# A change to a kernel

A Trainium2 kernel in raw Bass. Each change is traced through the code before it is run; then its result is given, and at the end why.

## The inputs

From the reference program:

~~~python
D_MODEL = 1024
BATCH = 1
SEQ = 512
DEPTH = 1
HEAD_DIM = 64
MOBA_HEADS = 8
MOBA_BLOCK = 256
MOBA_TOPK = 3
SWA_Q_HEADS = 8
SWA_KV_HEADS = 2
SWA_WINDOW = 128
N_REL_BUCKETS = 32
REL_MAX_DISTANCE = 2048
D_FF = 4 * D_MODEL
Q_CHUNK = 128
NORM_EPS = 1e-6
MOBA_WIDTH = MOBA_HEADS * HEAD_DIM
SWA_Q_WIDTH = SWA_Q_HEADS * HEAD_DIM
SWA_KV_WIDTH = SWA_KV_HEADS * HEAD_DIM
N_ATTN_HEADS = MOBA_HEADS + SWA_Q_HEADS
IN_WIDTH = 3 * MOBA_WIDTH + SWA_Q_WIDTH + 2 * SWA_KV_WIDTH + 2 * D_MODEL
kernel_name = "hybrid_moba_swa_gated_block"
_drawn_inputs = setup_inputs
def setup_inputs(seed: int = 0) -> dict:
    key = jax.random.key(seed)
    ks = jax.random.split(key, 20)
    f32 = jnp.float32
    nrm = lambda k, shape, s: jax.random.normal(k, shape, f32) * s
    return {
        "x": nrm(ks[0], (BATCH, SEQ, D_MODEL), 1.0),
        "rel_bias": nrm(ks[1], (N_REL_BUCKETS, N_ATTN_HEADS), 0.5),
        "g_mix": 1.0 + nrm(ks[2], (DEPTH, D_MODEL), 0.02),
        "w_in": nrm(ks[3], (DEPTH, D_MODEL, IN_WIDTH), D_MODEL ** -0.5),
        "b_gate": nrm(ks[4], (DEPTH, 2 * D_MODEL), 0.02),
        "q_norm_a": 1.0 + nrm(ks[5], (DEPTH, HEAD_DIM), 0.02),
        "k_norm_a": 1.0 + nrm(ks[6], (DEPTH, HEAD_DIM), 0.02),
        "q_norm_b": 1.0 + nrm(ks[7], (DEPTH, HEAD_DIM), 0.02),
        "k_norm_b": 1.0 + nrm(ks[8], (DEPTH, HEAD_DIM), 0.02),
        "sinks": nrm(ks[9], (DEPTH, SWA_Q_HEADS), 0.5),
        "w_branch_a": nrm(ks[10], (DEPTH, MOBA_WIDTH, D_MODEL), MOBA_WIDTH ** -0.5),
        "w_branch_b": nrm(ks[11], (DEPTH, SWA_Q_WIDTH, D_MODEL), SWA_Q_WIDTH ** -0.5),
        "w_out": nrm(ks[12], (DEPTH, D_MODEL, D_MODEL), D_MODEL ** -0.5),
        "g_ffn": 1.0 + nrm(ks[13], (DEPTH, D_MODEL), 0.02),
        "w_ff1": nrm(ks[14], (DEPTH, D_MODEL, D_FF), D_MODEL ** -0.5),
        "w_ff2": nrm(ks[15], (DEPTH, D_FF, D_MODEL), D_FF ** -0.5),
    }
def setup_inputs(seed=0):
    import zlib
    import numpy as np
    out = dict(_drawn_inputs(seed))
    spreads = {}
    factors = {'g_mix': 8.0,
     'b_gate': 8.0,
     'q_norm_a': 8.0,
     'k_norm_a': 8.0,
     'q_norm_b': 8.0,
     'k_norm_b': 8.0,
     'sinks': 29.841,
     'g_ffn': 8.669}
    for name, (base, spread) in spreads.items():
        noise = np.random.default_rng([zlib.crc32(name.encode()), seed]).standard_normal(out[name].shape)
        drawn = base * np.exp(spread * noise) if base else spread * noise
        out[name] = __import__('jax').numpy.asarray(drawn.astype(out[name].dtype))
    for name, factor in factors.items():
        out[name] = (out[name] * factor).astype(out[name].dtype)
    return out
~~~

## The kernel

This version passes the check below. Parts that the changes do not touch are left out, as marked.

~~~python
import numpy as np
import concourse.bass as bass
from concourse import mybir
from contextlib import ExitStack
D, S, HD, DFF = 1024, 512, 64, 4096
P = 128
KT = D // P
QT = S // P
NBUCKET, MAXDIST, WINDOW = 32, 2048, 128
EPS = 1e-6
MASK = -1e30
NH = 16
KV_B, V_B = 0, 5
N_QKV, N_GATE, N_BRANCH, N_OUT = 18, 16, 8, 8
G_GATE = N_QKV
G_BRANCH = G_GATE + N_GATE
G_OUT = G_BRANCH + N_BRANCH
G_FF = G_OUT + N_OUT
CHUNKS = 4
PER_CHUNK = 16
N_SLABS = G_FF + CHUNKS * PER_CHUNK
RAW, WS = 4, 2
FIRST = 2
N_REST = KT // FIRST - 1
WARM_UP = 10
QKV_KIND = ["k", "q", "q", "q", "q", "v"] + ["k", "q"] * 4 + ["v"] * 4
QKV_TILE = [0, 1, 2, 3, 4, 0] + [5, 9, 6, 10, 7, 11, 8, 12] + [1, 2, 3, 4]
Y_B, Y_A = 1, 9
C_MIX, C_FFN, C_BGATE, C_NORM, C_SINK, N_PAR = 0, 8, 16, 32, 36, 44
T_A, T_B, N_TAB = 0, 640, 1024
P_BASE = [0, 128, 384, 768]
def norm_column(slab):
    return C_NORM + (0 if slab < V_B else 2) + (QKV_KIND[slab] == "q")
def build(nc, x_t, slabs, params, table, onehot, tab_dram, out):
    F32, R = mybir.dt.float32, mybir.dt.float32r
    ALU, ACT = mybir.AluOpType, mybir.ActivationFunctionType
    ctx = ExitStack()
    with ctx:
        def sb(name, shape, dt):
            return ctx.enter_context(nc.sbuf_tensor(name, shape, dt))
        def sem(name):
            return ctx.enter_context(nc.semaphore(name))
        w_raw = sb("w_raw", [P, RAW, D], F32)
        w_hi, w_lo = sb("w_hi", [P, WS, D], R), sb("w_lo", [P, WS, D], R)
        x_hi, x_lo = sb("x_hi", [P, KT, S], R), sb("x_lo", [P, KT, S], R)
        qk_hi, qk_lo = sb("qk_hi", [P, 13, S], R), sb("qk_lo", [P, 13, S], R)
        even, odd = qk_hi, qk_lo
        k_lo = sb("k_lo", [P, 5, S], R)
        v_parts = sb("v_parts", [P, 5, QT, 4, HD], R)
        store = sb("store", [P, 16, S], F32)
        pt_hi, pt_lo = sb("pt_hi", [P, QT, S], R), sb("pt_lo", [P, QT, S], R)
        y_both = sb("y_both", [P, S], F32)
        probs = sb("probs", [P, 1280], F32)
        bias_m = sb("bias_m", [P, 2, S], F32)
# ... lines 55 to 61 left out
        bank = [ctx.enter_context(nc.psum_tensor(f"bank{i}", [P, 512], F32)) for i in range(8)]
# ... lines 63 to 65 left out
        r_root, r_root_sq = store[:, 6, :], store[:, 10, :]
        sq, mean_sq, root, root_sq, fix, pre = (store[:, j, :] for j in (14, 15, 8, 7, 9, 13))
        sq_hi, sq_lo = pt_hi[:, 0, :], pt_lo[:, 0, :]
        pre_v = store[:, 10, :]
        tab = bias_m[0:NH, :, :].rearrange("p a n -> p (a n)")
        hot = probs[0:NBUCKET + 1, 0:N_TAB]
        tabw = probs[0:NBUCKET + 1, N_TAB:N_TAB + NH]
        tmp_a, tmp_b = probs[:, 0:S], probs[:, S:2 * S]
        arrived = [sem(f"slab_arrived{i}") for i in range(RAW)]
        x_arrived = [sem(f"x_arrived{i}") for i in range(KT)]
        par_arrived = sem("par_arrived")
        tab_arrived = sem("tab_arrived")
        tab_stored = sem("tab_stored")
        bias_arrived = [sem("bias_arrived0"), sem("bias_arrived1")]
        out_stored = sem("out_stored")
        const_ready, ident_ready = sem("const_ready"), sem("ident_ready")
        par_ready = sem("par_ready")
        w_hi_ready, w_lo_ready = sem("w_hi_ready"), sem("w_lo_ready")
        slab_done = sem("slab_done")
        acc_read = sem("acc_read")
        x_hi_ready, x_lo_ready = sem("x_hi_ready"), sem("x_lo_ready")
        xsq_ready, xsum_ready = sem("xsq_ready"), sem("xsum_ready")
        first_arrived = [sem("first_arrived0"), sem("first_arrived1")]
        first_ready = sem("first_ready")
        rest_ready = sem("rest_ready")
        ms_done, ms_ready, r_root_ready, r_ready = (sem(n) for n in ("ms_done", "ms_ready", "r_root_ready", "r_ready"))
        tab_done, tab_copied = sem("tab_done"), sem("tab_copied")
        pre_ready, pre_v_ready = sem("pre_ready"), sem("pre_v_ready")
        sq_ready, ss_done, ss_read = sem("sq_ready"), sem("ss_done"), sem("ss_read")
        sq_lo_ready = sem("sq_lo_ready")
        root_ready, fix_ready = sem("root_ready"), sem("fix_ready")
        qk_hi_ready, qk_lo_ready = sem("qk_hi_ready"), sem("qk_lo_ready")
        k_twice_ready = sem("k_twice_ready")
        vt_done, v_hi_ready, v_lo_ready = sem("vt_done"), sem("v_hi_ready"), sem("v_lo_ready")
        scores_done, max_ready, neg_ready = sem("scores_done"), sem("max_ready"), sem("neg_ready")
        exp_ready, sink_ready = sem("exp_ready"), sem("sink_ready")
        den_ready, rec_ready, probs_ready = sem("den_ready"), sem("rec_ready"), sem("probs_ready")
        pt_done, pt_hi_ready, pt_lo_ready = sem("pt_done"), sem("pt_hi_ready"), sem("pt_lo_ready")
        pv_done, y_part_ready, y_sum_ready = sem("pv_done"), sem("y_part_ready"), sem("y_sum_ready")
        y_hi_ready, y_lo_ready = sem("y_hi_ready"), sem("y_lo_ready")
        gate_ready = sem("gate_ready")
        part_ready, m_ready = sem("part_ready"), sem("m_ready")
        m_hi_ready, m_lo_ready = sem("m_hi_ready"), sem("m_lo_ready")
        x2_arrived = [sem(f"x2_arrived{i}") for i in range(KT)]
        x1_hi_ready, x1_lo_ready = sem("x1_hi_ready"), sem("x1_lo_ready")
        x1sq_ready, x1sum_ready = sem("x1sq_ready"), sem("x1sum_ready")
        ms2_done, ms2_ready, r2_ready = sem("ms2_done"), sem("ms2_ready"), sem("r2_ready")
        relu_ready, u_hi_ready, u_lo_ready = sem("relu_ready"), sem("u_hi_ready"), sem("u_lo_ready")
        scaled_ready, rest_sum_ready = sem("scaled_ready"), sem("rest_sum_ready")
        out_ready = sem("out_ready")
        half_done = sem("half_done")
        def qk_count(slab):
            return sum(kind != "v" for kind in QKV_KIND[:slab])
        def v_count(slab):
            return sum(kind == "v" for kind in QKV_KIND[:slab])
        def read(g):
            return g - N_QKV + 1
        def acc(g):
            return bank[{3: 5, 4: 6}.get(g, g % 3)]
        N_QK, N_V = qk_count(N_QKV), v_count(N_QKV)
        def key_tiles(i, qt):
            return QT - 1 - qt, min(2, qt + 1) if i < 8 else qt + 1
        def order(i, qt):
            return QT * i + (QT - 1 - qt)
        HALVES = [(3, 2), (1, 0)]
        EVEN, ODD = slice(0, HD), slice(HD, P)
        def k_tile(t):
            return t - 4 if t else 0
        def y_tile(i):
            return (Y_B + i // 2) if i < 8 else (Y_A + i // 2 - 4)
        def y_part(i):
            return store[0:HD, 15, :] if i < NH - 2 else bias_m[0:HD, 0, :]
        def y_rows(i):
            return slice(HD * (i % 2), HD * (i % 2) + HD)
        HALF_TOKENS = [slice(0, S // 2), slice(S // 2, S)]
        block = ctx.enter_context(nc.Block())
        @block.sync
        def _(sp):
            def load_slab(g):
                if g >= RAW:
                    if g < RAW + 2:
                        sp.wait_ge(first_ready, g - RAW + 1)
                    if g > RAW:
                        sp.wait_ge(w_lo_ready, g - RAW)
                    else:
                        sp.wait_ge(rest_ready, N_REST)
                sp.dma_start(w_raw[:, g % RAW, :], slabs[g]).then_inc(arrived[g % RAW], 16)
            def load_first(g):
                sp.dma_start(w_raw[:, g, 0:FIRST * P], slabs[g][:, 0:FIRST * P]).then_inc(first_arrived[g], 16)
            def load_rest(g):
                sp.dma_start(w_raw[:, g, FIRST * P:D], slabs[g][:, FIRST * P:D]).then_inc(arrived[g], 16)
            def load_bias(i):
                if i >= 2:
                    sp.wait_ge(max_ready, QT * (i - 1))
                else:
                    sp.wait_ge(tab_stored, 16)
                at, n = (T_B, 2 * P) if i < 8 else (T_A, S)
                src = bass.AP(tensor=tab_dram.tensor, offset=i * N_TAB + at, ap=[[1, P], [1, n]])
                sp.dma_start(bias_m[:, i % 2, 0:n], src).then_inc(bias_arrived[i % 2], 16)
# ... lines 165 to 175 left out
            for g in range(2, G_FF):
# ... lines 177 to 179 left out
                if g == 16:
                    load_bias(0)
                    load_bias(1)
                if 2 <= g - 22 < NH:
                    load_bias(g - 22)
                if G_BRANCH + 6 <= g < G_OUT + 6:
# ... lines 186 to 188 left out
                load_slab(g)
            with sp.Fori(0, CHUNKS) as c:
                for k in range(PER_CHUNK):
                    g = sp.snap(c * PER_CHUNK + (G_FF + k))
                    sp.wait_ge(w_lo_ready, c * PER_CHUNK + (G_FF + k - RAW))
                    sp.dma_start(w_raw[:, (G_FF + k) % RAW, :],
                                 slabs[bass.ds(g, 1)].rearrange("a p n -> (a p) n")
                                 ).then_inc(arrived[(G_FF + k) % RAW], 16)
            for n in range(KT - 1):
                sp.wait_ge(out_ready, n + 1)
                sp.dma_start(out[n], store[:, 8 + n, :]).then_inc(out_stored, 16)
            for h, part in enumerate(HALF_TOKENS):
                sp.wait_ge(out_ready, KT + h)
                sp.dma_start(out[KT - 1][:, part], store[:, 8 + KT - 1, part]).then_inc(out_stored, 16)
            sp.wait_ge(out_stored, 16 * (KT + 1))
        @block.gpsimd
        def _(pool):
            pool.memset(ident[:, :], 0.0).then_inc(ident_ready, 1)
            pool.wait_ge(ident_ready, 1)
            pool.affine_select(out=ident[:, :], in_=ident[:, :], compare_op=ALU.not_equal, fill=1.0,
                               base=0, pattern=[[-1, P]], channel_multiplier=1).then_inc(ident_ready, 1)
            def split_lo(g, count):
                pool.wait_ge(w_hi_ready, count)
                pool.tensor_tensor(w_lo[:, g % WS, :], w_raw[:, g % RAW, :],
                                   w_hi[:, g % WS, :].bitcast(F32), ALU.subtract).then_inc(w_lo_ready, 1)
            for g in range(2):
                pool.wait_ge(w_hi_ready, 2 * g + 2)
                for k in range(FIRST, KT, FIRST):
                    part = slice(P * k, P * (k + FIRST))
                    pool.tensor_tensor(w_lo[:, g, part], w_raw[:, g, part], w_hi[:, g, part].bitcast(F32),
                                       ALU.subtract).then_inc(w_lo_ready if g and k + FIRST == KT else rest_ready, 1)
            with pool.Fori(0, (N_SLABS - 2) // RAW) as c:
                for k in range(RAW):
                    split_lo(2 + k, c * RAW + (2 + k + 3))
        @block.scalar
        def _(act):
            def split_hi(g, c=None):
                at = 0 if c is None else c * PER_CHUNK
                act.wait_ge(arrived[g % RAW], 16 * (g // RAW + 1) + (0 if c is None else c * (16 * PER_CHUNK // RAW)))
                if g >= WS:
                    act.wait_ge(slab_done, at + (g - WS + 1))
                act.activation(w_hi[:, g % WS, :], w_raw[:, g % RAW, :], ACT.Copy).then_inc(w_hi_ready, 1)
            def hi_part(g, part, loaded):
                act.wait_ge(loaded, 16)
                act.activation(w_hi[:, g, part], w_raw[:, g, part], ACT.Copy).then_inc(w_hi_ready, 1)
            act.preload_act_table_set("natural_log_exp_and_others")
            act.wait_ge(par_arrived, 16)
            for k in range(KT):
                if k == 1:
                    hi_part(0, slice(0, FIRST * P), first_arrived[0])
                if k == 2:
                    hi_part(0, slice(FIRST * P, D), arrived[0])
                act.wait_ge(x_arrived[k], 16)
                act.activation(x_hi[:, k, :], store[:, k, :], ACT.Copy,
                               scale=par[:, C_MIX + k:C_MIX + k + 1]).then_inc(x_hi_ready, 1)
            hi_part(1, slice(0, FIRST * P), first_arrived[1])
            hi_part(1, slice(FIRST * P, D), arrived[1])
            for k in range(KT):
                if k == 3:
                    split_hi(2)
# ... lines 249 to 251 left out
            def qkv_square(g):
                if QKV_KIND[g] != "v":
                    n = qk_count(g)
                    act.wait_ge(slab_done, g + 1)
                    if n:
                        act.wait_ge(sq_lo_ready, n)
                        act.wait_ge(ss_done, n)
                    act.activation(sq_hi, acc(g)[:, :], ACT.Square).then_inc(sq_ready, 1)
                    act.activation(sq, acc(g)[:, :], ACT.Square).then_inc(sq_ready, 1)
            def power(out_, square, in_, ready, count):
                act.activation(out_, in_, ACT.Ln).then_inc(ready, 1)
                act.wait_ge(ready, count - 2)
                act.activation(out_, out_, ACT.Exp, scale=-0.5).then_inc(ready, 1)
                act.wait_ge(ready, count - 1)
                act.activation(square, out_, ACT.Square).then_inc(ready, 1)
            def qkv_hi(g):
                t = QKV_TILE[g]
                if QKV_KIND[g] != "v":
                    act.wait_ge(pre_ready, qk_count(g) + 1)
                    act.activation(even[EVEN, t, :], pre[EVEN, :], ACT.Copy)
                    act.activation(odd[ODD, t, :], pre[ODD, :], ACT.Copy).then_inc(qk_hi_ready, 1)
                else:
                    act.wait_ge(vt_done, v_count(g) + 1)
                    act.activation(v_parts[:, t, :, 0::2, :],
                                   bank[5][:, :].rearrange("p (t e d) -> p t e d", t=QT, e=2),
                                   ACT.Copy).then_inc(v_hi_ready, 1)
            def qkv_root(g):
                if QKV_KIND[g] != "v":
                    n = qk_count(g)
                    act.wait_ge(ss_read, n + 1)
                    if n:
                        act.wait_ge(fix_ready, 2 * n)
                    power(root, root_sq, mean_sq, root_ready, 3 * n + 3)
            for g in range(N_QKV):
                if g and QKV_KIND[g - 1] == "v":
                    qkv_hi(g - 1)
                if g == 1:
# ... lines 289 to 301 left out
                if g == 4:
                    act.wait_ge(ms_ready, 1)
                    power(r_root, r_root_sq, r_inv_sq, r_root_ready, 3)
                if g and QKV_KIND[g - 1] != "v":
                    qkv_hi(g - 1)
                if g:
                    qkv_root(g)
            def exps(i, half):
                act.wait_ge(neg_ready, 2 * i + half + 1)
                for qt in HALVES[half]:
                    n = P * key_tiles(i, qt)[1]
                    s = probs[:, P_BASE[qt]:P_BASE[qt] + n]
                    act.activation(s, s, ACT.Exp, bias=neg[:, qt:qt + 1],
                                   accum_out=den[:, qt:qt + 1]).then_inc(exp_ready, 1)
                if i < 8:
                    a = HALVES[half][1]
                    act.activation(sink_e[:, a:a + 2], neg[:, a:a + 2], ACT.Exp,
                                   bias=par[:, C_SINK + i:C_SINK + i + 1]).then_inc(sink_ready, 1)
            def probs_t_hi(i, qt):
                n = order(i, qt)
                k0, nk = key_tiles(i, qt)
                act.wait_ge(pt_done, n + 1)
                act.activation(pt_hi[:, k0:k0 + nk, P * qt:P * qt + P],
                               bank[6 - n % 2][:, 0:P * nk].rearrange("p (k q) -> p k q", k=nk),
                               ACT.Copy).then_inc(pt_hi_ready, 1)
            def gate(n):
                for j in (n, 8 + n):
                    act.wait_ge(acc_read, read(G_GATE + j))
                    act.activation(store[:, j, :], store[:, j, :], ACT.Sigmoid,
                                   bias=par[:, C_BGATE + j:C_BGATE + j + 1]).then_inc(gate_ready, 1)
            def y_hi(i):
                act.wait_ge(y_sum_ready, i + 1)
                act.activation(qk_hi[:, y_tile(i), :], y_both[:, :], ACT.Copy).then_inc(y_hi_ready, 1)
            exps(0, 0)
            qkv_hi(N_QKV - 1)
            exps(0, 1)
            for i in range(NH):
                probs_t_hi(i, 3)
                probs_t_hi(i, 2)
                split_hi(G_GATE + 2 + i)
                if i + 1 < NH:
                    exps(i + 1, 0)
                probs_t_hi(i, 1)
                probs_t_hi(i, 0)
                if i and i % 2 == 0:
                    y_hi(i - 1)
                if i + 1 < NH:
                    exps(i + 1, 1)
                else:
# ... lines 351 to 353 left out
                act.activation(y_part(i), bank[7][HD:P, :], ACT.Copy).then_inc(y_part_ready, 1)
            y_hi(NH - 1)
            for n in range(N_BRANCH):
                split_hi(G_BRANCH + n + 2)
# ... lines 358 to 370 left out
            def up(j, c, last=False):
                g = G_FF + j
                at = c * PER_CHUNK
                act.wait_ge(slab_done, at + (g + 1))
                act.activation(tmp_a, bank[g % 2][:, :], ACT.Relu).then_inc(relu_ready, 1)
                if isinstance(c, int):
                    split_hi(g + 2 + c * PER_CHUNK)
                else:
                    split_hi(g + 2, c)
                act.wait_ge(acc_read, at + read(g))
                act.activation(x_hi[:, j, :], tmp_b, ACT.Copy).then_inc(u_hi_ready, 1)
            act.wait_ge(x1sum_ready, N_OUT - 1)
            with act.Fori(0, CHUNKS - 1) as c:
                for j in range(8):
                    up(j, c)
# ... lines 386 to 389 left out
            for n in range(6):
                split_hi(N_SLABS - 8 + n + 2)
        @block.vector
        def _(dve):
# ... lines 394 to 404 left out
            def split_first(g):
                part = slice(0, FIRST * P)
                dve.wait_ge(w_hi_ready, 2 * g + 1)
                dve.tensor_tensor(w_lo[:, g, part], w_raw[:, g, part], w_hi[:, g, part].bitcast(F32),
                                  ALU.subtract).then_inc(first_ready, 1)
            for k in range(KT):
                if k == 1:
                    split_first(0)
                dve.wait_ge(x_hi_ready, k + 1)
                dve.scalar_tensor_tensor(out=x_lo[:, k, :], in0=store[:, k, :],
                                         scalar=par[:, C_MIX + k:C_MIX + k + 1],
                                         in1=x_hi[:, k, :].bitcast(F32), op0=ALU.mult,
                                         op1=ALU.subtract).then_inc(x_lo_ready, 1)
            split_first(1)
            for k in range(1, KT):
# ... lines 420 to 423 left out
            def refine(out_, root_, square, x, ready, count):
                dve.scalar_tensor_tensor(out=out_, in0=square, scalar=-0.5, in1=x, op0=ALU.mult,
                                         op1=ALU.mult).then_inc(ready, 1)
                dve.wait_ge(ready, count - 1)
                dve.scalar_tensor_tensor(out=out_, in0=out_, scalar=1.5, in1=root_, op0=ALU.add,
                                         op1=ALU.mult).then_inc(ready, 1)
            def qk_split_squares(g):
                if QKV_KIND[g] != "v":
                    n = qk_count(g)
                    dve.wait_ge(sq_ready, 2 * n + 2)
                    if n:
                        dve.wait_ge(ss_done, n)
                    dve.tensor_tensor(sq_lo, sq, sq_hi.bitcast(F32), ALU.subtract).then_inc(sq_lo_ready, 1)
            def qk_mean(g):
                if QKV_KIND[g] != "v":
                    n = qk_count(g)
                    dve.wait_ge(ss_done, n + 1)
                    if n == 0:
                        dve.wait_ge(ms_done, 1)
                        dve.tensor_scalar(r_inv_sq, bank[6][:, :], EPS, None, ALU.add).then_inc(ms_ready, 1)
                        dve.wait_ge(ms_ready, 1)
                    else:
                        dve.wait_ge(fix_ready, 2 * n)
                    dve.scalar_tensor_tensor(out=mean_sq, in0=r_inv_sq, scalar=EPS, in1=bank[3 + n % 2][:, :],
                                             op0=ALU.mult, op1=ALU.add).then_inc(ss_read, 1)
            def qk_refine(g):
                if QKV_KIND[g] != "v":
                    n = qk_count(g)
                    dve.wait_ge(root_ready, 3 * n + 3)
                    if n:
                        dve.wait_ge(pre_ready, n)
                    refine(fix, root, root_sq, mean_sq, fix_ready, 2 * n + 2)
            def qk_norm(g):
                if QKV_KIND[g] != "v":
                    n = qk_count(g)
                    dve.wait_ge(fix_ready, 2 * n + 2)
                    if n:
                        dve.wait_ge(qk_lo_ready, n)
                    dve.wait_ge(par_ready, 2)
                    c = norm_column(g)
                    to = pre[:, ::-1] if QKV_KIND[g] == "k" else pre
                    dve.scalar_tensor_tensor(out=to, in0=acc(g)[:, :], scalar=par[:, c:c + 1],
                                             in1=fix, op0=ALU.mult, op1=ALU.mult).then_inc(pre_ready, 1)
            def v_scale(g):
                if QKV_KIND[g] == "v":
                    n = v_count(g)
                    dve.wait_ge(slab_done, g + 1)
                    dve.wait_ge(r_ready, 2)
                    if n:
                        dve.wait_ge(v_lo_ready, n)
                    dve.tensor_tensor(pre_v[:, ::-1], acc(g)[:, :], r_all[:, :], ALU.mult).then_inc(pre_v_ready, 1)
            def qkv_lo(g):
                t = QKV_TILE[g]
                if QKV_KIND[g] != "v":
                    dve.wait_ge(qk_hi_ready, qk_count(g) + 1)
                    if QKV_KIND[g] == "q":
                        lo_even, lo_odd = even[ODD, t, :], odd[EVEN, t, :]
                    else:
                        kt = k_tile(t)
                        lo_even, lo_odd = k_lo[EVEN, kt, :], k_lo[ODD, kt, :]
                    dve.tensor_tensor(lo_even, pre[EVEN, :], even[EVEN, t, :].bitcast(F32), ALU.subtract)
                    dve.tensor_tensor(lo_odd, pre[ODD, :], odd[ODD, t, :].bitcast(F32),
                                      ALU.subtract).then_inc(qk_lo_ready, 1)
                else:
                    dve.wait_ge(v_hi_ready, v_count(g) + 1)
                    dve.tensor_tensor(v_parts[:, t, :, 1::2, :],
                                      bank[5][:, :].rearrange("p (t e d) -> p t e d", t=QT, e=2),
                                      v_parts[:, t, :, 0::2, :].bitcast(F32),
                                      ALU.subtract).then_inc(v_lo_ready, 1)
            def k_twice(t):
                dve.tensor_copy(even[ODD, t, :], even[EVEN, t, :].bitcast(F32))
                dve.tensor_copy(odd[EVEN, t, :], odd[ODD, t, :].bitcast(F32)).then_inc(k_twice_ready, 1)
            for g in range(N_QKV):
                if g >= N_QKV - 4:
                    k_twice(5 + g - (N_QKV - 4))
                if g == N_QKV - 1:
                    k_twice(0)
                if g and QKV_KIND[g - 1] == "v":
                    qkv_lo(g - 1)
                v_scale(g)
                if g > 3:
                    qk_refine(g - 1)
                qk_split_squares(g)
                if 1 <= g <= 3:
                    qk_refine(g - 1)
                if g:
                    qk_norm(g - 1)
                qk_mean(g)
                if g and QKV_KIND[g - 1] != "v":
                    qkv_lo(g - 1)
                if g == V_B - 1:
                    dve.wait_ge(r_root_ready, 3)
                    refine(r_all[:, :], r_root, r_root_sq, r_inv_sq, r_ready, 2)
                if g == 9:
                    dve.wait_ge(tab_done, 1)
                    dve.tensor_copy(tab[:, 0:S], bank[7][0:NH, :]).then_inc(tab_copied, 1)
                    dve.tensor_copy(tab[:, S:N_TAB], bank[6][0:NH, :]).then_inc(tab_copied, 1)
            def scores_max(i, half):
                for qt in HALVES[half]:
                    n = order(i, qt)
                    k0, nk = key_tiles(i, qt)
                    dve.wait_ge(scores_done, n + 1)
                    if qt == 3:
                        dve.wait_ge(bias_arrived[i % 2], 16 * (i // 2 + 1))
                    dve.tensor_tensor_reduce(
                        out=probs[:, P_BASE[qt]:P_BASE[qt] + P * nk], in0=bank[2 + (n + 1) % 3][:, 0:P * nk],
                        in1=bias_m[:, i % 2, 0:P * nk], scale=1.0, scalar=-3e38,
                        op0=ALU.add, op1=ALU.max, accum_out=top[:, qt:qt + 1]).then_inc(max_ready, 1)
                a = HALVES[half][1]
                dve.wait_ge(max_ready, QT * i + 2 * half + 2)
                if i < 8:
                    dve.tensor_scalar(neg[:, a:a + 2], top[:, a:a + 2], par[:, C_SINK + i:C_SINK + i + 1],
                                      -1.0, ALU.max, ALU.mult).then_inc(neg_ready, 1)
                else:
                    dve.tensor_scalar(neg[:, a:a + 2], top[:, a:a + 2], -1.0, None,
                                      ALU.mult).then_inc(neg_ready, 1)
            def normalise(i, half):
                a = HALVES[half][1]
                dve.wait_ge(exp_ready, QT * i + 2 * half + 2)
                if i < 8:
                    dve.wait_ge(sink_ready, 2 * i + half + 1)
                    dve.tensor_tensor(den[:, a:a + 2], den[:, a:a + 2], sink_e[:, a:a + 2],
                                      ALU.add).then_inc(den_ready, 1)
                    dve.wait_ge(den_ready, 2 * i + half + 1)
                dve.reciprocal(rec[:, a:a + 2], den[:, a:a + 2]).then_inc(rec_ready, 1)
                dve.wait_ge(rec_ready, 2 * i + half + 1)
                for qt in HALVES[half]:
                    s = probs[:, P_BASE[qt]:P_BASE[qt] + P * key_tiles(i, qt)[1]]
                    dve.tensor_scalar(s, s, rec[:, qt:qt + 1], None, ALU.mult).then_inc(probs_ready, 1)
            def probs_t_lo(i, qt):
                n = order(i, qt)
                k0, nk = key_tiles(i, qt)
                dve.wait_ge(pt_hi_ready, n + 1)
                dve.tensor_tensor(pt_lo[:, k0:k0 + nk, P * qt:P * qt + P],
                                  bank[6 - n % 2][:, 0:P * nk].rearrange("p (k q) -> p k q", k=nk),
                                  pt_hi[:, k0:k0 + nk, P * qt:P * qt + P].bitcast(F32),
                                  ALU.subtract).then_inc(pt_lo_ready, 1)
            def gate_scale(j):
                dve.wait_ge(slab_done, G_GATE + j + 1)
                dve.tensor_tensor(store[:, j, :], bank[j % 2][:, :], r_all[:, :],
                                  ALU.mult).then_inc(acc_read, 1)
            scores_max(0, 0)
            normalise(0, 0)
            qkv_lo(N_QKV - 1)
            scores_max(0, 1)
            normalise(0, 1)
            def y_sum(i):
                dve.wait_ge(y_part_ready, i + 1)
                if i > 1 and i % 2 == 0:
                    dve.wait_ge(y_lo_ready, i // 2)
                dve.tensor_tensor(y_both[y_rows(i), :], bank[7][0:HD, :], y_part(i), ALU.add).then_inc(y_sum_ready, 1)
            def y_lo(i):
                t = y_tile(i)
                dve.wait_ge(y_hi_ready, i // 2 + 1)
                dve.tensor_tensor(qk_lo[:, t, :], y_both[:, :], qk_hi[:, t, :].bitcast(F32),
                                  ALU.subtract).then_inc(y_lo_ready, 1)
            for i in range(NH):
                probs_t_lo(i, 3)
                probs_t_lo(i, 2)
                if i + 1 < NH:
                    scores_max(i + 1, 0)
                gate_scale(i)
                if i > 1 and i % 2:
                    y_lo(i - 2)
                if i:
                    y_sum(i - 1)
                probs_t_lo(i, 1)
                probs_t_lo(i, 0)
                if i + 1 < NH:
                    normalise(i + 1, 0)
                    scores_max(i + 1, 1)
                    normalise(i + 1, 1)
            y_sum(NH - 1)
            y_lo(NH - 1)
            for n in range(N_BRANCH):
                g = G_BRANCH + n
                dve.wait_ge(slab_done, g + 1)
                dve.wait_ge(gate_ready, 2 * n + 2)
                if n:
                    dve.wait_ge(m_lo_ready, n)
                dve.tensor_tensor(tmp_a, bank[2 * (n % 2) + 1][:, :], store[:, n, :],
                                  ALU.mult).then_inc(part_ready, 1)
                dve.tensor_tensor(tmp_b, bank[2 * (n % 2)][:, :], store[:, 8 + n, :],
                                  ALU.mult).then_inc(acc_read, 1)
                dve.wait_ge(part_ready, n + 1)
                dve.wait_ge(acc_read, read(g))
                dve.tensor_tensor(tmp_a, tmp_a, tmp_b, ALU.add).then_inc(m_ready, 1)
                dve.wait_ge(m_hi_ready, n + 1)
                dve.tensor_tensor(x_lo[:, n, :], tmp_a, x_hi[:, n, :].bitcast(F32),
                                  ALU.subtract).then_inc(m_lo_ready, 1)
            for n in range(N_OUT):
                g = G_OUT + n
# ... lines 616 to 621 left out
                dve.scalar_tensor_tensor(out=qk_lo[:, n, :], in0=store[:, n, :],
                                         scalar=par[:, C_FFN + n:C_FFN + n + 1],
                                         in1=qk_hi[:, n, :].bitcast(F32), op0=ALU.mult,
                                         op1=ALU.subtract).then_inc(x1_lo_ready, 1)
                if n:
                    dve.wait_ge(x1sq_ready, n + 1)
# ... lines 628 to 631 left out
            def up(j, c):
                g = G_FF + j
                dve.wait_ge(relu_ready, c * 8 + (j + 1))
                if j:
                    dve.wait_ge(u_lo_ready, c * 8 + j)
                dve.tensor_tensor(tmp_b, tmp_a, tmp_a, ALU.mult).then_inc(acc_read, 1)
                dve.wait_ge(u_hi_ready, c * 8 + (j + 1))
                dve.tensor_tensor(x_lo[:, j, :], tmp_b, x_hi[:, j, :].bitcast(F32),
                                  ALU.subtract).then_inc(u_lo_ready, 1)
            with dve.Fori(0, CHUNKS - 1) as c:
                for j in range(8):
                    up(j, c)
# ... lines 644 to 654 left out
            for n in range(8):
                g = N_SLABS - 8 + n
                o = store[:, 8 + n, :]
                dve.wait_ge(r2_ready, 1)
# ... lines 659 to 661 left out
                dve.wait_ge(rest_sum_ready, n + 1)
                for h, part in enumerate(HALF_TOKENS if n == 7 else [slice(0, S)]):
                    if n < 7 or h:
                        dve.wait_ge(slab_done, g + 1)
# ... lines 666 to 674 left out
        def _(pe):
            def products(out_, pairs, start, stop):
                last = None
                for a, (wh, wl, xh, xl) in enumerate(pairs):
                    first, end = start and a == 0, stop and a == len(pairs) - 1
                    pe.matmul(out_, wh, xh, start=first, stop=False)
                    pe.matmul(out_, wh, xl, start=False, stop=False)
                    last = pe.matmul(out_, wl, xh, start=False, stop=end)
                return last
            def weight(g, kt):
                c = slice(P * kt, P * kt + P)
                return w_hi[:, g % WS, c], w_lo[:, g % WS, c]
            def slab_part(g, acc, moving, kts, start=True, stop=True):
                return products(acc[:, :], [weight(g, kt) + moving(kt) for kt in kts], start, stop)
            def from_x(kt):
                return x_hi[:, kt, :], x_lo[:, kt, :]
            def from_qk(kt):
                return qk_hi[:, kt, :], qk_lo[:, kt, :]
            def head_norm_sum(g):
                n = qk_count(g)
                pe.wait_ge(sq_lo_ready, n + 1)
                if n >= 2:
                    pe.wait_ge(ss_read, n - 1)
                o = bank[3 + n % 2][:, :]
                pe.matmul(o, head_ones, sq_hi, start=True, stop=False)
                pe.matmul(o, head_ones, sq_lo, start=False, stop=True).then_inc(ss_done, 1)
            def v_transpose(g):
                pe.wait_ge(pre_v_ready, v_count(g) + 1)
                if v_count(g):
                    pe.wait_ge(v_lo_ready, v_count(g))
                for t in range(QT):
                    last = pe.transpose(bank[5][:, P * t:P * t + P], pre_v[:, P * t:P * t + P], ident[:, :])
                last.then_inc(vt_done, 1)
            def after(g):
                if QKV_KIND[g] == "v":
                    v_transpose(g)
                else:
                    head_norm_sum(g)
            def qkv_read(g):
                if QKV_KIND[g] == "v":
                    pe.wait_ge(pre_v_ready, v_count(g) + 1)
                else:
                    pe.wait_ge(pre_ready, qk_count(g) + 1)
            def mean_square(total, out_):
                return pe.matmul(out_[:, :], ones[:, :].to_broadcast([P, P]), total, start=True, stop=True)
# ... lines 720 to 724 left out
            AFTER = {2: 7, 3: 6, 4: 5, 5: 7}
            for g in range(N_QKV):
                if g > 1:
                    pe.wait_ge(w_lo_ready, g)
                if g > 4:
                    qkv_read(g - 3)
                if g == 4:
                    pe.wait_ge(ms_ready, 1)
                for kt in range(KT):
                    if g < 2:
                        if kt < FIRST:
                            pe.wait_ge(first_ready, g + 1)
                        elif g and kt >= KT - FIRST:
                            pe.wait_ge(w_lo_ready, 1)
                        else:
                            pe.wait_ge(rest_ready, N_REST * g + kt // FIRST)
                    if g == 0:
                        pe.wait_ge(x_lo_ready, kt + 1)
                    last = slab_part(g, acc(g), from_x, [kt], kt == 0, kt == KT - 1)
                    if g == 2 and kt == 2:
                        pe.wait_ge(xsum_ready, KT - 1)
                        mean_square(x_sum, bank[6]).then_inc(ms_done, 1)
                        after(0)
                    if g == 8 and kt == 6:
                        pe.wait_ge(tab_arrived, 32)
                        pe.matmul(bank[7][0:NH, :], tabw, hot[:, 0:S], start=True, stop=True)
                        pe.matmul(bank[6][0:NH, :], tabw, hot[:, S:N_TAB], start=True,
                                  stop=True).then_inc(tab_done, 1)
                    if g >= 2 and kt == AFTER.get(g, 3 if QKV_KIND[g - 1] != "v" else 5):
                        after(g - 1)
                last.then_inc(slab_done, 1)
            def scores(i, qt):
                n = order(i, qt)
                own, parts = (ODD, odd) if i % 2 else (EVEN, even)
                q = (1 + i // 2) if i < 8 else (Y_A + i // 2 - 4)
                k = 0 if i < 8 else 5 + i // 2 - 4
# ... lines 761 to 765 left out
                pe.matmul(o, parts[:, q, qs], parts[:, k, ks], start=True, stop=False)
                pe.matmul(o, parts[own, q, qs], k_lo[own, k_tile(k), ks], start=False,
                          stop=True).then_inc(scores_done, 1)
            def probs_transpose(i, qt):
                n = order(i, qt)
                pe.wait_ge(probs_ready, n + 1)
                if n >= 2:
                    pe.wait_ge(pt_lo_ready, n - 1)
                for j in range(key_tiles(i, qt)[1]):
                    at = P_BASE[qt] + P * j
                    last = pe.transpose(bank[6 - n % 2][:, P * j:P * j + P], probs[:, at:at + P], ident[:, :])
                last.then_inc(pt_done, 1)
            def values(i):
                pe.wait_ge(pt_lo_ready, QT * (i + 1))
                if i:
                    pe.wait_ge(y_sum_ready, i)
                v = 0 if i < 8 else 1 + i // 2 - 4
                e = i % 2
                for kt in reversed(range(QT)):
                    q0 = P * (QT - 1 - kt)
                    q1 = min(S, q0 + 2 * P) if i < 8 else S
                    both = v_parts[:, v, kt, 2 * e:2 * e + 2, :].rearrange("p a d -> p (a d)")
                    pe.matmul(bank[7][:, q0:q1], both, pt_hi[:, kt, q0:q1], start=(kt == QT - 1), stop=False,
                              skip_group_check=True)
                    last = pe.matmul(bank[7][0:HD, q0:q1], v_parts[:, v, kt, 2 * e, :],
                                     pt_lo[:, kt, q0:q1], start=False, stop=(kt == 0), skip_group_check=True)
                last.then_inc(pv_done, 1)
            def gate_part(j, kts, stop):
                g = G_GATE + j
                if kts[0] == 0:
                    pe.wait_ge(w_lo_ready, g)
                    if j < 2:
                        qkv_read(g - 3)
                    else:
                        pe.wait_ge(acc_read, read(g - 2))
                last = slab_part(g, bank[j % 2], from_x, kts, kts[0] == 0, stop)
                if stop:
                    last.then_inc(slab_done, 1)
            pe.wait_ge(qk_lo_ready, N_QK)
            pe.wait_ge(k_twice_ready, 5)
            scores(0, 3)
            scores(0, 2)
# ... lines 808 to 810 left out
            scores(0, 0)
            after(N_QKV - 1)
            gate_part(0, [3, 4, 5, 6, 7], True)
            for i in range(NH - 1):
                probs_transpose(i, 3)
                if i == 0:
# ... lines 817 to 819 left out
                scores(i + 1, 2)
                gate_part(i + 1, [0, 1, 2], False)
                probs_transpose(i, 1)
                probs_transpose(i, 0)
                scores(i + 1, 1)
                scores(i + 1, 0)
                gate_part(i + 1, [3, 4, 5, 6, 7], True)
                values(i)
            def branch_b(n, kts=(0, 1, 2, 3)):
                g = G_BRANCH + n
                if kts[0] == 0:
                    pe.wait_ge(w_lo_ready, g)
                    if n == 0:
                        pe.wait_ge(acc_read, read(g - 2))
                    elif n == 1:
                        pe.wait_ge(max_ready, QT * NH)
                    else:
                        pe.wait_ge(acc_read, read(g - 2))
                slab_part(g, bank[2 * (n % 2)], lambda kt: from_qk(Y_B + kt), kts, kts[0] == 0, kts[-1] == 3)
            def branch_a(n, kts):
                last = slab_part(G_BRANCH + n, bank[2 * (n % 2) + 1], lambda kt: from_qk(Y_A + kt - 4), kts,
                                 kts[0] == 4, kts[-1] == 7)
                if kts[-1] == 7:
                    last.then_inc(slab_done, 1)
            probs_transpose(NH - 1, 3)
            probs_transpose(NH - 1, 2)
            branch_b(0)
            probs_transpose(NH - 1, 1)
            probs_transpose(NH - 1, 0)
            pe.wait_ge(acc_read, read(G_BRANCH - 1))
            pe.wait_ge(y_lo_ready, NH // 2 - 1)
            branch_a(0, [4, 5, 6])
            values(NH - 1)
            branch_b(1)
            pe.wait_ge(y_lo_ready, NH // 2)
            branch_a(0, [7])
            branch_a(1, [4, 5, 6, 7])
            for n in range(2, N_BRANCH):
                branch_b(n)
                branch_a(n, [4, 5, 6, 7])
            for n in range(N_OUT):
                g = G_OUT + n
                pe.wait_ge(w_lo_ready, g)
                if n >= 2:
                    pe.wait_ge(acc_read, read(g - 2))
                for kt in range(KT):
                    if n == 0:
                        pe.wait_ge(m_lo_ready, kt + 1)
                    last = slab_part(g, bank[4 + n % 2], from_x, [kt], kt == 0, kt == KT - 1)
                last.then_inc(slab_done, 1)
            def feed_forward(c, last_chunk=False):
                at = c * PER_CHUNK
                for j in range(8):
                    g = G_FF + j
                    pe.wait_ge(w_lo_ready, at + g)
                    pe.wait_ge(acc_read, at + read(g - 2))
                    for kt in range(KT):
                        if j == 0:
                            pe.wait_ge(x1_lo_ready, kt + 1)
                        last = slab_part(g, bank[g % 2], from_qk, [kt], kt == 0, kt == KT - 1)
                    last.then_inc(slab_done, 1)
                for n in range(8):
                    g = G_FF + 8 + n
                    pe.wait_ge(w_lo_ready, at + g)
                    pe.wait_ge(acc_read, at + read(g - 2))
                    if last_chunk and n == 7:
                        for part, b, done in zip(HALF_TOKENS, (g % 2, 2), (half_done, slab_done)):
                            last = products(bank[b][:, part], [weight(g, kt) + tuple(a[:, part] for a in from_x(kt))
# ... lines 888 to 894 left out
                    last.then_inc(slab_done, 1)
            with pe.Fori(0, CHUNKS - 1) as c:
                feed_forward(c)
            pe.wait_ge(x1sum_ready, N_OUT - 1)
            mean_square(r_all[:, :], bank[6]).then_inc(ms2_done, 1)
            feed_forward(CHUNKS - 1, True)
def rel_bucket(n):
    n = np.maximum(n, 0)
    exact = NBUCKET // 2
    nf = np.maximum(n, 1).astype(np.float32)
    large = exact + (np.log(nf / np.float32(exact)) / np.float32(np.log(MAXDIST / exact))
                     * np.float32(NBUCKET - exact)).astype(np.int32)
    return np.where(n < exact, n, np.minimum(large, NBUCKET - 1))
def distance_onehot():
    hot = np.zeros((NBUCKET + 1, N_TAB), np.float32)
    for at, n, limit in ((T_A, T_B, S), (T_B, N_TAB - T_B, WINDOW)):
        d = np.arange(n) - (P - 1)
        row = np.where((d >= 0) & (d < limit), rel_bucket(d), NBUCKET)
        hot[row, at + np.arange(n)] = 1.0
    return hot
def as_slabs(w):
    n = w.shape[1] // P
    return w.reshape(KT, P, n, P).transpose(2, 1, 0, 3).reshape(n, P, D)
def kernel(**inputs):
    import concourse.bacc as bacc
    from concourse.bass_utils import run_bass_kernel_spmd
    a = {k: np.asarray(v) for k, v in inputs.items()}
# ... lines 922 to 924 left out
    at = np.cumsum([0, wa, wa, wa, wa, 2 * HD, 2 * HD, D])
# ... lines 926 to 929 left out
    w_qkv = np.concatenate([kb, qb, vb, *kq, va, ga, gb], axis=1)
    branch_b = a["w_branch_b"][0].reshape(8, HD, D)[order_b].reshape(wa, D)
    w_branch = np.concatenate([branch_b, a["w_branch_a"][0]], axis=0)
    ff1 = as_slabs(a["w_ff1"][0]).reshape(CHUNKS, 8, P, D)
    ff2 = np.stack([as_slabs(w) for w in a["w_ff2"][0].reshape(CHUNKS, D, D)])
    slabs = np.concatenate([as_slabs(w_qkv), as_slabs(w_branch), as_slabs(a["w_out"][0]),
                            np.concatenate([ff1, ff2], axis=1).reshape(CHUNKS * PER_CHUNK, P, D)])
    def columns(v):
        return v.reshape(-1, P).T
    def twice(v):
        return np.tile(v.reshape(-1, 1), (2, 1))
    params = np.concatenate(
        [columns(a["g_mix"]), columns(a["g_ffn"]), columns(a["b_gate"]), twice(a["k_norm_b"]),
         twice(a["q_norm_b"]), twice(a["k_norm_a"]), twice(a["q_norm_a"]),
         np.tile(a["sinks"].reshape(1, 8)[:, order_b], (P, 1))], axis=1)
# ... lines 945 to 952 left out
    aps = [nc.dram_tensor(k, v.shape, F32, kind="ExternalInput").ap() for k, v in arrays.items()]
    tab_dram = nc.dram_tensor("tab_dram", (NH, N_TAB), F32, kind="Internal").ap()
    out = nc.dram_tensor("out", (KT, P, S), F32, kind="ExternalOutput").ap()
# ... lines 956 to 959 left out
~~~

## The check

Each version is built for the chip and then run in the instruction-level simulator with its race detector on. The run must end, and the outputs must be finite and agree with the reference within bounds. A version can fail by a data race, a semaphore race, a deadlock, NaN or inf, wrong values, a read of memory that it has not written, or a refusal by the build. The simulator fills memory that was never written with NaN and refuses most reads of bytes that still belong to an earlier tile.

## Change 1, to the kernel above

~~~diff
--- before.py
+++ after.py
@@ -19,12 +19,14 @@
 CHUNKS = 4
 PER_CHUNK = 16
 N_SLABS = G_FF + CHUNKS * PER_CHUNK
+LOOP_FROM = 22
 RAW, WS = 4, 2
 FIRST = 2
 N_REST = KT // FIRST - 1
 WARM_UP = 10
 QKV_KIND = ["k", "q", "q", "q", "q", "v"] + ["k", "q"] * 4 + ["v"] * 4
 QKV_TILE = [0, 1, 2, 3, 4, 0] + [5, 9, 6, 10, 7, 11, 8, 12] + [1, 2, 3, 4]
+K_SLAB = {t: g for g, t in enumerate(QKV_TILE) if QKV_KIND[g] == "k"}
 Y_B, Y_A = 1, 9
 C_MIX, C_FFN, C_BGATE, C_NORM, C_SINK, N_PAR = 0, 8, 16, 32, 36, 44
 T_A, T_B, N_TAB = 0, 640, 1024
@@ -95,7 +97,7 @@
         sq_lo_ready = sem("sq_lo_ready")
         root_ready, fix_ready = sem("root_ready"), sem("fix_ready")
         qk_hi_ready, qk_lo_ready = sem("qk_hi_ready"), sem("qk_lo_ready")
-        k_twice_ready = sem("k_twice_ready")
+        even_lo_ready, k_twice_ready = sem("even_lo_ready"), sem("k_twice_ready")
         vt_done, v_hi_ready, v_lo_ready = sem("vt_done"), sem("v_hi_ready"), sem("v_lo_ready")
         scores_done, max_ready, neg_ready = sem("scores_done"), sem("max_ready"), sem("neg_ready")
         exp_ready, sink_ready = sem("exp_ready"), sem("sink_ready")
@@ -217,9 +219,29 @@
                     part = slice(P * k, P * (k + FIRST))
                     pool.tensor_tensor(w_lo[:, g, part], w_raw[:, g, part], w_hi[:, g, part].bitcast(F32),
                                        ALU.subtract).then_inc(w_lo_ready if g and k + FIRST == KT else rest_ready, 1)
-            with pool.Fori(0, (N_SLABS - 2) // RAW) as c:
+            def qk_split_lo(g, s):
+                t, n = QKV_TILE[g], qk_count(g)
+                pool.wait_ge(qk_hi_ready, n + 1)
+                pool.wait_ge(w_lo_ready, s)
+                if QKV_KIND[g] == "q":
+                    lo_even, lo_odd = even[ODD, t, :], odd[EVEN, t, :]
+                else:
+                    kt = k_tile(t)
+                    lo_even, lo_odd = k_lo[EVEN, kt, :], k_lo[ODD, kt, :]
+                pool.tensor_tensor(lo_even, pre[EVEN, :], even[EVEN, t, :].bitcast(F32),
+                                   ALU.subtract).then_inc(even_lo_ready, 1)
+                pool.wait_ge(even_lo_ready, n + 1)
+                pool.tensor_tensor(lo_odd, pre[ODD, :], odd[ODD, t, :].bitcast(F32),
+                                   ALU.subtract).then_inc(qk_lo_ready, 1)
+                pool.wait_ge(qk_lo_ready, n + 1)
+            for s in range(2, LOOP_FROM):
+                split_lo(s, s + 3)
+                g = s - 4 if s <= V_B + 3 else s - 3
+                if 0 <= g < N_QKV and QKV_KIND[g] != "v":
+                    qk_split_lo(g, s)
+            with pool.Fori(0, (N_SLABS - LOOP_FROM) // RAW) as c:
                 for k in range(RAW):
-                    split_lo(2 + k, c * RAW + (2 + k + 3))
+                    split_lo(LOOP_FROM + k, c * RAW + (LOOP_FROM + k + 3))
         @block.scalar
         def _(act):
             def split_hi(g, c=None):
@@ -472,25 +494,16 @@
                     if n:
                         dve.wait_ge(v_lo_ready, n)
                     dve.tensor_tensor(pre_v[:, ::-1], acc(g)[:, :], r_all[:, :], ALU.mult).then_inc(pre_v_ready, 1)
-            def qkv_lo(g):
-                t = QKV_TILE[g]
-                if QKV_KIND[g] != "v":
-                    dve.wait_ge(qk_hi_ready, qk_count(g) + 1)
-                    if QKV_KIND[g] == "q":
-                        lo_even, lo_odd = even[ODD, t, :], odd[EVEN, t, :]
-                    else:
-                        kt = k_tile(t)
-                        lo_even, lo_odd = k_lo[EVEN, kt, :], k_lo[ODD, kt, :]
-                    dve.tensor_tensor(lo_even, pre[EVEN, :], even[EVEN, t, :].bitcast(F32), ALU.subtract)
-                    dve.tensor_tensor(lo_odd, pre[ODD, :], odd[ODD, t, :].bitcast(F32),
-                                      ALU.subtract).then_inc(qk_lo_ready, 1)
-                else:
+            def v_split_lo(g):
+                if QKV_KIND[g] == "v":
+                    t = QKV_TILE[g]
                     dve.wait_ge(v_hi_ready, v_count(g) + 1)
                     dve.tensor_tensor(v_parts[:, t, :, 1::2, :],
                                       bank[5][:, :].rearrange("p (t e d) -> p t e d", t=QT, e=2),
                                       v_parts[:, t, :, 0::2, :].bitcast(F32),
                                       ALU.subtract).then_inc(v_lo_ready, 1)
             def k_twice(t):
+                dve.wait_ge(qk_hi_ready, qk_count(K_SLAB[t]) + 1)
                 dve.tensor_copy(even[ODD, t, :], even[EVEN, t, :].bitcast(F32))
                 dve.tensor_copy(odd[EVEN, t, :], odd[ODD, t, :].bitcast(F32)).then_inc(k_twice_ready, 1)
             for g in range(N_QKV):
@@ -499,7 +512,7 @@
                 if g == N_QKV - 1:
                     k_twice(0)
                 if g and QKV_KIND[g - 1] == "v":
-                    qkv_lo(g - 1)
+                    v_split_lo(g - 1)
                 v_scale(g)
                 if g > 3:
                     qk_refine(g - 1)
@@ -509,8 +522,6 @@
                 if g:
                     qk_norm(g - 1)
                 qk_mean(g)
-                if g and QKV_KIND[g - 1] != "v":
-                    qkv_lo(g - 1)
                 if g == V_B - 1:
                     dve.wait_ge(r_root_ready, 3)
                     refine(r_all[:, :], r_root, r_root_sq, r_inv_sq, r_ready, 2)
@@ -564,7 +575,7 @@
                                   ALU.mult).then_inc(acc_read, 1)
             scores_max(0, 0)
             normalise(0, 0)
-            qkv_lo(N_QKV - 1)
+            v_split_lo(N_QKV - 1)
             scores_max(0, 1)
             normalise(0, 1)
             def y_sum(i):
@@ -578,13 +589,17 @@
                 dve.tensor_tensor(qk_lo[:, t, :], y_both[:, :], qk_hi[:, t, :].bitcast(F32),
                                   ALU.subtract).then_inc(y_lo_ready, 1)
             for i in range(NH):
+                if i == NH - 1:
+                    gate_scale(i)
+                    y_lo(i - 2)
                 probs_t_lo(i, 3)
                 probs_t_lo(i, 2)
                 if i + 1 < NH:
                     scores_max(i + 1, 0)
-                gate_scale(i)
-                if i > 1 and i % 2:
-                    y_lo(i - 2)
+                if i < NH - 1:
+                    gate_scale(i)
+                    if i > 1 and i % 2:
+                        y_lo(i - 2)
                 if i:
                     y_sum(i - 1)
                 probs_t_lo(i, 1)
@@ -843,16 +858,19 @@
                     last.then_inc(slab_done, 1)
             probs_transpose(NH - 1, 3)
             probs_transpose(NH - 1, 2)
-            branch_b(0)
+            branch_b(0, [0, 1, 2])
             probs_transpose(NH - 1, 1)
             probs_transpose(NH - 1, 0)
+            branch_b(0, [3])
             pe.wait_ge(acc_read, read(G_BRANCH - 1))
             pe.wait_ge(y_lo_ready, NH // 2 - 1)
-            branch_a(0, [4, 5, 6])
+            branch_a(0, [4])
             values(NH - 1)
-            branch_b(1)
+            branch_a(0, [5, 6])
+            branch_b(1, [0, 1, 2])
             pe.wait_ge(y_lo_ready, NH // 2)
             branch_a(0, [7])
+            branch_b(1, [3])
             branch_a(1, [4, 5, 6, 7])
             for n in range(2, N_BRANCH):
                 branch_b(n)
~~~

### Trace

1. Hunks in order.
 - Constants: `LOOP_FROM = 22`; `K_SLAB` maps a k tile to its slab.
 - Semaphore `even_lo_ready` is added.
 - Pool: the subtractions for `lo_even`, `lo_odd` (in `qk_hi`, `qk_lo`, `k_lo`) move here from DVE; slabs 2..21 are unrolled, the rest loop from 22.
 - DVE: `qkv_lo` becomes `v_split_lo`, v only; `k_twice` gains a wait on `qk_hi_ready`; the q/k call in the slab loop goes.
 - DVE: at head 15, `gate_scale(15)` and `y_lo(13)` move ahead of `probs_t_lo(15, 3)`.
 - PE: `branch_b(0)`, `branch_a(0)`, `branch_b(1)` are cut into parts on banks 0, 1, 2.

2. Does the Pool loop still cover every slab? N_QKV 18, G_GATE 18, G_BRANCH 34, G_OUT 42, G_FF 50, N_SLABS 114. (114-22)/4 = 23 trips exactly, slabs 22..113. The argument `LOOP_FROM + k` = 22..25 gives slots mod 4 of 2,3,0,1 and mod 2 of 0,1,0,1, right for every c because RAW is 4. Slabs 0 and 1 add two increments each to `w_hi_ready`, so slab g needs g+3: the unrolled part passes `s + 3`, the loop `c*4 + 25 + k`. `w_lo_ready` is 1 after slab 1 and s after slab s, which is the value `qk_split_lo` waits for.

3. Is each q/k slab split once, in order? For s <= 8, g = s-4: s=4..8 give g=0..4. For s=9, g=6; s=16 gives 13. Slab 5 is v and is never selected. s=17..20 give v slabs, s=21 gives 18, out of range. That is 13 calls, with n = `qk_count(g)` = 0..12, so `qk_lo_ready` ends at 13 = N_QK, what PE waits for. One engine supplies all increments of `even_lo_ready` and `qk_lo_ready`, each waited for at n+1 before the next, so no wait is met by a wrong increment.

4. Are the Pool operands legal? `pre`, `even`, `odd`, `k_lo` are all SBUF; no PSUM. Each instruction covers 64 partitions from 0 or 64. Both inputs share a start, while a q output starts on the other half. The Trainium skill does not say that a Pool output must start where its inputs do. DVE did the same shift before; that does not settle Pool, so a small doubt stays. The F32 minus F32 into float32r form is already used for `w_lo`. The skill's GPSIMD page warns that consecutive Pool instructions are no barrier between cores; here the reads are of ACT and DVE output, each behind `qk_hi_ready`, and explicit waits separate the Pool instructions.

5. Is `pre` overwritten while Pool reads it? `qk_norm(g)` waits `qk_lo_ready >= n`. That increment hangs on `lo_odd`, issued after `even_lo_ready >= n+1`, so both reads are over; ACT's reads precede them through `qk_hi_ready`. `gate_scale(13)` later writes `store[:, 13, :]`, the same bytes, but only after PE has waited `qk_lo_ready >= 13` and done scores and gates. Closed.

6. What did the removed DVE wait on `qk_hi_ready` also protect? `k_twice` read the ACT copies under it; now it waits `qk_count(K_SLAB[t]) + 1`: K_SLAB is {0:0, 5:6, 6:8, 7:10, 8:12}, so values 1, 6, 8, 10, 12. Its targets `even[ODD]`, `odd[EVEN]` of k tiles are not Pool targets, since Pool writes `k_lo` for k. The bank reuse: slab 3 sits in bank 5, read by `qk_norm(3)`, and `v_transpose(5)` writes bank 5 inside slab 6. Slab 6 first runs `qkv_read(3)`, a wait for `pre_ready >= 4`. Bank 6 (slab 4) is rewritten at slab 8; slab 7 waits `pre_ready >= 5`. `fix` and `mean_sq` keep their own waits on `pre_ready` and `fix_ready`.

7. Can Pool block the weights it must supply? First trip: after `split_lo(4)`, Pool waits for `qk_hi_ready >= 1`. `qkv_hi(0)` is in ACT iteration 1 and needs `head_norm_sum(0)` in PE slab 2; slab 2 needs only `split_lo(2)`. Meanwhile `qk_norm(1)` waits for Pool's first result, and so for `split_hi(4)`. The ACT calls that split slabs 3..19 are in left-out lines 289 to 301, partly left out; printed calls begin again at slab 20 and the left-out lines precede `qkv_hi(g - 1)` for q/k. A call `split_hi(g + 2)` per iteration fits the ends, though it is not printed.

8. A middle trip under that reading, s=9, g=6: `split_hi(9)` is in ACT iteration 7, `qkv_hi(6)` later in it. `pre_ready` for 6 needs `qk_norm(6)` in DVE iteration 7, after squares of slab 7 and the norm sum of 6 in PE slab 7. Slabs 7, 8, 9 are all split by then. `qk_norm(6)` also waits `qk_lo_ready >= 5`, from s=8, already passed. Last trip, s=16, g=13: the norm sum is in slab 14, split at s=14. Each trip waits on older slabs only.

9. Does the sync queue join a cycle? `load_slab(g)` waits `w_lo_ready >= g-4`. Pool's wait at s needs slabs through s-2 on PE for the late form, already loaded. The table copy at DVE iteration 9 ends after slab 9's norm sum, in PE slab 10; slab 10 is split before `qk_split_lo(7)` at s=10, which `qk_norm(8)` needs. No increment comes from a later slab.

10. The head 15 move. `gate_scale(15)` waits `slab_done >= 34`, set by `gate_part(15, [3..7], True)` in PE trip 14, before `values(14)`. `y_lo(13)` waits `y_hi_ready >= 7`, from ACT's `y_hi(13)` at i=14, which needs `y_sum(13)`, already issued in DVE trip 14. Neither needs `probs_t_lo(15, 3)`. `gate_scale(15)` writes store 15, the old `y_part(13)`; its reader `y_sum(13)` comes before it, and `y_lo(13)`'s wait follows, so is the write early? DVE trip 14 after `y_sum(13)` holds `normalise(15, 1)`, which waits `rec_ready` of its own reciprocal, issued later on the strict FIFO; the read is ahead of the write there, as it was. `y_both` is rewritten by `y_sum(14)` only after `y_lo_ready >= 7`.

11. The PE cuts. `branch_b(0, [0, 1, 2])` opens bank 0 with start true at kt 0 after `acc_read >= 15`, gate 14's read. Transposes then use banks 5 and 6. `branch_b(0, [3])` has start false, stop true, takes no second wait, and uses the same slab 34 slot. Bank 1 opens at `branch_a(0, [4])` after `acc_read >= 16`; `values(15)` writes bank 7; then kts 5, 6. These read tiles 9..11, covered by `y_lo_ready >= 7`; kt 7 reads tile 12 after 8. Bank 2 opens after `max_ready >= 64` and closes with `branch_b(1, [3])` from slab 35 in the other slot, before bank 3's group. Every open group has its own bank, so no `first_mm` clears another's bits, as the PSUM page of the Trainium skill requires. Increments of `slab_done` stay in slab order, 35 then 36.

12. Could `values(15)` wait on something after it? It needs `y_sum_ready >= 15` and `pt_lo_ready >= 64`; both come from DVE trip 15, whose inputs are transposes and `values(14)`, issued earlier on PE.

13. Weighing: no certain fault emerges. The riskiest new access is Pool's read of `pre` and `even` across engines, closed by `qk_norm`'s wait on `qk_lo_ready` and Pool's on `qk_hi_ready`. What remains is the left-out ACT order (a possible deadlock if different) and the half shift on Pool. The forecast is that it passes.

Verdict before the run: it passes the check (chance of passing: 87 in 100).

### Result

The version passed the check.

## Why change 1 passed

A near version failed with a data race:

~~~text
RaceCondition: Serialization hazard (Pool instruction with Q7 core 4 reading SBUF partitions 64-79 then Pool instruction with Q7 core 0 reading SBUF partitions 64-79): the earlier instruction is Pool instruction #16 and engine Pool is only synchronized with Pool instructions through #14 when the current instruction issues; two Q7 cores both reading, or both writing, the same 16 SBUF partitions at the same time can corrupt data and hang the Pool engine (seen on trn2 hardware). Make the Pool engine wait for the earlier instruction's completion before it issues the current one.
Earlier instruction:
[cut]
~~~

From that version to this one (the hunks that bear on the fault; 3 others are left out):

~~~diff
--- before.py
+++ after.py
@@ -98,5 +98,5 @@
         root_ready, fix_ready = sem("root_ready"), sem("fix_ready")
         qk_hi_ready, qk_lo_ready = sem("qk_hi_ready"), sem("qk_lo_ready")
-        k_twice_ready = sem("k_twice_ready")
+        even_lo_ready, k_twice_ready = sem("even_lo_ready"), sem("k_twice_ready")
         vt_done, v_hi_ready, v_lo_ready = sem("vt_done"), sem("v_hi_ready"), sem("v_lo_ready")
         scores_done, max_ready, neg_ready = sem("scores_done"), sem("max_ready"), sem("neg_ready")
@@ -220,7 +220,8 @@
                     pool.tensor_tensor(w_lo[:, g, part], w_raw[:, g, part], w_hi[:, g, part].bitcast(F32),
                                        ALU.subtract).then_inc(w_lo_ready if g and k + FIRST == KT else rest_ready, 1)
-            def qk_split_lo(g):
+            def qk_split_lo(g, s):
                 t, n = QKV_TILE[g], qk_count(g)
                 pool.wait_ge(qk_hi_ready, n + 1)
+                pool.wait_ge(w_lo_ready, s)
                 if QKV_KIND[g] == "q":
                     lo_even, lo_odd = even[ODD, t, :], odd[EVEN, t, :]
@@ -228,12 +229,15 @@
                     kt = k_tile(t)
                     lo_even, lo_odd = k_lo[EVEN, kt, :], k_lo[ODD, kt, :]
-                pool.tensor_tensor(lo_even, pre[EVEN, :], even[EVEN, t, :].bitcast(F32), ALU.subtract)
+                pool.tensor_tensor(lo_even, pre[EVEN, :], even[EVEN, t, :].bitcast(F32),
+                                   ALU.subtract).then_inc(even_lo_ready, 1)
+                pool.wait_ge(even_lo_ready, n + 1)
                 pool.tensor_tensor(lo_odd, pre[ODD, :], odd[ODD, t, :].bitcast(F32),
                                    ALU.subtract).then_inc(qk_lo_ready, 1)
+                pool.wait_ge(qk_lo_ready, n + 1)
             for s in range(2, LOOP_FROM):
                 split_lo(s, s + 3)
                 g = s - 4 if s <= V_B + 3 else s - 3
                 if 0 <= g < N_QKV and QKV_KIND[g] != "v":
-                    qk_split_lo(g)
+                    qk_split_lo(g, s)
             with pool.Fori(0, (N_SLABS - LOOP_FROM) // RAW) as c:
                 for k in range(RAW):
~~~

The easiest place to break is Pool's half-height work next to a full-height `split_lo`. The deciding rule is the message's: two Q7 cores may not both read, or both write, the same 16 partitions at once. Cores count from the operand's start, so `split_lo` reads partitions 64-79 with core 4, while `pre[ODD, :]`, starting at 64, reads them with core 0. A Pool instruction does not hold back the next one (GPSIMD skill page).

The near version lacked `pool.wait_ge(w_lo_ready, s)`. Its message has core 4 then core 0 reading 64-79. The operands are not printed; the pair is likely a `split_lo` and the following `lo_odd`, because a 64-partition split uses only cores 0 to 3.

`split_lo(s)` raises `w_lo_ready` to s, so this wait completes it before either split starts. It also orders a q tile's `lo_even` write to `even[ODD, t, :]`, again core 0 on 64-79. `even_lo_ready` and the closing `pool.wait_ge(qk_lo_ready, n + 1)` finish both splits before the next `split_lo`; that reverse order is not named by the message, and a run without only those waits is not run. In the kernel before the change these splits ran on DVE, with no Q7 cores involved.

The trace in hindsight. Step 4 decided it, but only in part: "explicit waits separate the Pool instructions" is true, yet the core overlap is never worked out and `pool.wait_ge(w_lo_ready, s)` is not tied to it.

Step 13 is false in calling "Pool's read of `pre` and `even` across engines" the riskiest access: the near version failed on two Pool instructions, which `qk_hi_ready` and `qk_norm`'s wait do not order.

Step 9's "`load_slab(g)` waits `w_lo_ready >= g-4`" is too wide: slabs 2 and 3 have no such wait, and slab 4 waits `rest_ready` at 3.

Steps 7 and 8 guessed the left-out ACT order; the pass shows no deadlock in that run. The shifted Pool output built and simulated; the chip is not run.

To carry over. When work moves to Pool with operands starting at partition 64 beside 128-partition Pool instructions, list which Q7 core touches each 16-partition group in each operand, and find a completion wait between any two Pool instructions whose cores differ there.
